# A change to a kernel

A Trainium2 kernel in Tile. Each change is traced through the code before it is run; then its result is given, and at the end why.

## The inputs

From the reference program:

~~~python
D_MODEL = 1024
BATCH = 1
SEQ = 512
DEPTH = 1
HEAD_DIM = 64
N_HEADS = 8
N_KV_HEADS = 2
GROUP = N_HEADS // N_KV_HEADS
WINDOW = 128
BLOCK = 128
ATTN_SCALE = HEAD_DIM ** -0.5
ATTN_WIDTH = N_HEADS * HEAD_DIM
KV_WIDTH = N_KV_HEADS * HEAD_DIM
CONV_GROUPS = 8
CONV_WIDTH = CONV_GROUPS * 64
CONV_K = 3
IN_WIDTH = ATTN_WIDTH + 2 * KV_WIDTH + 3 * CONV_WIDTH + 2 * D_MODEL
D_FF = 2816
FFN_CONV_K = 3
NORM_EPS = 1e-5
HEAD_DIM_2 = D_MODEL // 16
NSA_HEADS = 6
NSA_KV_GROUPS = 2
NSA_HPG = NSA_HEADS // NSA_KV_GROUPS
CMP_BLOCK = 32
CMP_STRIDE = 16
CMP_HIDDEN = 2 * HEAD_DIM_2
SLC_BLOCK = 64
SLC_TOPN = 16
WINDOW_2 = 512
NSA_QBLOCK = 64
FORCE_BONUS = 1000.0
NEG_BIG = -1e30
LB_FLOOR = 1e-30
SB_HEADS = 4
SB_QBLOCK = 128
HG_HEADS = 6
HG_KDIM = HEAD_DIM_2
HG_VDIM = HEAD_DIM_2
HG_CHUNK = 64
NUM_BUCKETS = 32
MAX_DISTANCE = 128
D_NSA = NSA_HEADS * HEAD_DIM_2
D_KV = NSA_KV_GROUPS * HEAD_DIM_2
D_SB = SB_HEADS * HEAD_DIM_2
D_HG = HG_HEADS * HG_VDIM
LN_EPS = 1e-5
def setup_inputs(seed=0):
    out = dict(first_inputs(seed))
    for name, value in second_inputs(seed + 1).items():
        if name != "x":
            out[name + "_2"] = value
    return out
def setup_inputs(seed=0):
    import zlib
    import numpy as np
    out = dict(_drawn_inputs(seed))
    spreads = {}
    factors = {'sinks': 8.0,
     'ffn_norm': 3.853,
     'cmp_pos_2': 8.0,
     'w_ck1_2': 5.496,
     'w_ck2_2': 5.618,
     'hg_norm_w_2': 5.923,
     'ln_b_2': 2.667,
     'rel_bias_2': 5.353}
    for name, (base, spread) in spreads.items():
        noise = np.random.default_rng([zlib.crc32(name.encode()), seed]).standard_normal(out[name].shape)
        drawn = base * np.exp(spread * noise) if base else spread * noise
        out[name] = jnp.asarray(drawn.astype(out[name].dtype))
    for name, factor in factors.items():
        out[name] = (out[name] * factor).astype(out[name].dtype)
    return out
~~~

## The kernel

This version passes the check below. Parts that the changes do not touch are left out, as marked.

~~~python
import math
from contextlib import ExitStack
import numpy as np
import concourse.bass as bass
import concourse.tile as tile
from concourse import mybir
from concourse._compat import with_exitstack
F32 = mybir.dt.float32
F32R = mybir.dt.float32r
BF16 = mybir.dt.bfloat16
U8 = mybir.dt.uint8
AF = mybir.ActivationFunctionType
ALU = mybir.AluOpType
AX = mybir.AxisListType
P = 128
T = 512
D = 1024
KT = 8
NEG = -1e30
ALPHA = 2.0 ** 0.25
NFF = 22
SM = {}
_off = 0
for _n, _w in (
    ("mix", 8), ("ffn", 8), ("fin", 8), ("bin", 34), ("cw", 12), ("fcw", 132),
    ("sink", 8), ("pos", 32), ("hgn", 3), ("lb", 3),
):
    SM[_n] = (_off, _w)
    _off += _w
SMW = _off
CM = {}
_off = 0
for _n, _w in (
    ("ident", 128), ("bones", 128), ("ntri", 128), ("m8", 128),
    ("band", 256), ("valid", 1),
):
    CM[_n] = (_off, _w)
    _off += _w
CMW = _off
IN2 = {}
for _n, _c in (("nq", 3), ("kc", 0), ("vc", 0), ("ks", 0), ("vs", 0), ("kw", 0), ("vw", 0), ("bq", 2), ("bk", 2),
               ("bv", 2), ("gq", 3), ("gf", 3), ("gi", 3), ("z", 8)):
    for _i in range(max(_c, 1)):
        IN2[(_n, _i) if _c else _n] = len(IN2)
WARM = 10
RATE_A = [0.593, 0.587, 0.591, 0.741, 0.778]
RATE_B = [0.318, 0.367, 0.286, 0.332, 0.497]
ORDER = [('gf', 0), ('gq', 0), 'kc', ('gi', 0), 'ng', 'vc', ('nq', 0), ('gf', 1), ('gq', 1), ('nq', 2), 'kw', 'ks', 'vs', ('bq', 0), ('gi', 1), ('gf', 2), 'vw', ('bk', 0), ('nq', 1), ('bv', 0), ('gq', 2), ('gi', 2), ('bq', 1), ('bk', 1), ('bv', 1)]
SEQ = [('g', 0), ('g', 1), ('b', 0), ('g', 2), ('b', 1)]
KORD = [6, 5, 7, 0, 3, 1, 4, 2]
ORDER += [("z", _c) for _c in KORD]
@with_exitstack
def tile_net(ctx, tc, a, out):
    nc = tc.nc
    V, A, G, TE = nc.vector, nc.scalar, nc.gpsimd, nc.tensor
    PSUM = bass.MemoryType.PSUM
    cp = ctx.enter_context(tc.tile_pool(name="cp", bufs=1))
    wp = ctx.enter_context(tc.tile_pool(name="wp", bufs=2))
    xp = ctx.enter_context(tc.tile_pool(name="xp", bufs=16))
    hp = ctx.enter_context(tc.tile_pool(name="hp", bufs=1))
    qp = ctx.enter_context(tc.tile_pool(name="qp", bufs=8))
    dp = ctx.enter_context(tc.tile_pool(name="dp", bufs=1, space=bass.MemoryType.DRAM))
    pm = ctx.enter_context(tc.tile_pool(name="pm", bufs=1, space=PSUM))
    count = [0]
    def nm(s):
        count[0] += 1
        return f"{s}{count[0]}"
    SLOTS = {"r": 8, "np": 20, "gp": 8, "hk": 8, "lv": 6, "bi": 6, "nk": 8, "dk": 4}
    def tl(tag, d=F32):
        return hp.tile([P, T], d, tag=tag, name=nm(tag), bufs=SLOTS[tag])
    def xt(d=F32R):
        return xp.tile([P, T], d, tag="x", name=nm("x"))
    def rt(d=F32):
        return tl("r", d)
    turn = [0]
    def wk(d=F32):
        turn[0] += 1
        return tl("dk" if turn[0] % 3 == 0 else "nk", d)
    def of(tag):
        return lambda d=F32: tl(tag, d)
    def small(w):
        return qp.tile([P, w], F32, tag=f"q{w}", name=nm("q"), bufs={6: 1, 8: 4, 20: 4, 32: 2, 192: 2, 64: 2}.get(w, 6))
    PB = {"m": 2, "ga": 2, "gb": 2, "oa": 1, "ob": 1}
    banks = {t: [] for t in PB}
    def bank(tag):
        t = pm.tile([P, T], F32, tag=tag, name=nm("p" + tag), bufs=PB[tag])
        banks[tag].append(t.name)
        return t
    def freed(tag, n):
        left, found = set(banks[tag][:-n][-PB[tag]:]), []
        for i in reversed(nc.cur_bb.bb.instructions):
            if not left:
                break
            if i.engine != mybir.EngineType.PE:
                read = {z.bass_ap.tensor.name for z in i.ins if hasattr(z, "bass_ap")} & left
                if read:
                    left -= read
                    found.append(i.name)
        return found
    def stt(o, i0, s, i1, op0, op1):
        V.scalar_tensor_tensor(o, i0, s, i1, op0, op1)
    def tt(o, i0, i1, op):
        V.tensor_tensor(o, i0, i1, op)
    def mm(o, l, r, start=True, stop=True):
        return TE.matmul(o, l, r, start=start, stop=stop)
    def run(products, after=()):
        with tc.high_priority(offset=1000):
            for p in products:
                i = p().ins
                for z in after:
                    tc.add_manual_dep(i, z if isinstance(z, str) else z.ins.name, mybir.DependencyInfo(
                        mybir.DependencyClass.Sync, mybir.DependencyReason.DATA), reason="run")
    def later(*a):
        return lambda: mm(*a)
    done = set()
    act6 = []
    def need(*keys):
        while not all(k in done for k in keys):
            yield None
    def paced(g, rate):
        for c in g:
            yield c if c is None else c / rate
    def paced2(g, rate):
        while True:
            try:
                c = next(g)
            except StopIteration as e:
                return e.value
            yield c if c is None else c / rate
    def drive(*tasks):
        live = [[0.0, rate, g] for g, rate in tasks]
        while live:
            for t in sorted(live, key=lambda z: z[0]):
                try:
                    c = next(t[2])
                except StopIteration:
                    live.remove(t)
                    break
                if c is not None:
                    t[0] += c / t[1]
                    break
            else:
                raise RuntimeError("nothing can go on")
    def raw_tile():
        return wp.tile([P, 8, P], F32, tag="raw", name=nm("raw"), bufs=2)
    def fetch(src, nk, w=P):
        raw = raw_tile()[:, :nk, :w]
        nc.sync.dma_start(raw, src)
        return raw
    def split_w(raw, cuts=(0, 8)):
        nk, w = raw.shape[1], raw.shape[2]
        wh = wp.tile([P, 8, P], F32R, tag="wh", name=nm("wh"), bufs=2)[:, :nk, :w]
        wl = wp.tile([P, 8, P], F32R, tag="wl", name=nm("wl"), bufs=2)[:, :nk, :w]
        with tc.high_priority(offset=100):
            for c0, c1 in zip(cuts, cuts[1:]):
                c = slice(c0, min(c1, nk))
                A.copy(wh[:, c], raw[:, c])
                tt(wl[:, c], raw[:, c], wh[:, c].bitcast(F32), ALU.subtract)
        return wh, wl
    class Weights:
        def __init__(self, srcs):
            self.srcs, self.raw, self.w, self.n = srcs, [], [], 0
        def ahead(self, loads, splits):
            while len(self.raw) < min(loads, len(self.srcs)):
                self.raw.append(fetch(*self.srcs[len(self.raw)]))
            while len(self.w) < min(splits, len(self.raw)):
                self.w.append(split_w(self.raw[len(self.w)]))
        def take(self):
            n = self.n
            self.n += 1
            self.ahead(n + 4, n + 2)
            return self.w[n]
    def dense(ws, xs, use, pre=None, tag="m", rows=P, hold=None):
        ps = bank(tag)[:rows]
        k, c = 0, 0
        while k < len(xs):
            wh, wl = ws.take()
            for n in range(wh.shape[1]):
                xh, xl = xs[k]
                mm(ps, wh[:, n], xh, k == 0, False)
                mm(ps, wh[:, n], xl, False, False)
                mm(ps, wl[:, n], xh, False, k == len(xs) - 1)
                k += 1
                c += 1
                if c == 2:
                    c = 0
                    yield 1.3
        if hold is not None and pre is None:
            hold.append((use, ps))
        else:
            if pre:
                pre()
            for u, p in hold or ():
                u(p)
            use(ps)
        yield 0.65 * c
    def alt(n):
        return ("m", "oa", "m", "ob")[n % 4]
    def split(src, scale=None, new=None):
        h, l = new(F32R), new(F32R)
        if scale is None:
            A.copy(h, src)
            tt(l, src, h.bitcast(F32), ALU.subtract)
        else:
            A.activation(h, src, AF.Copy, scale=scale)
            stt(l, src, scale, h.bitcast(F32), ALU.mult, ALU.subtract)
        return h, l
    def last_act():
        return next(i for i in reversed(nc.cur_bb.bb.instructions) if i.engine == mybir.EngineType.Activation)
    def act_set(name):
        tc.keep_in_program_order(A.preload_act_table_set(name))
    def rsqrt(ms, dst, wk=wk):
        y = wk()
        if not act6:
            act_set("natural_log_exp_and_others")
        A.activation(y, ms, AF.Ln)
        A.activation(y, y, AF.Exp, scale=-0.5)
        t = wk()
        tt(t, y, y, ALU.mult)
        tt(t, t, ms, ALU.mult)
        V.tensor_scalar(t, t, -0.5, 1.5, ALU.mult, ALU.add)
        tt(dst, y, t, ALU.mult)
    def rms_scale(sq, dst):
        ps = bank("gb")
        for n, s in enumerate(sq):
            mm(ps, ones, s, n == 0, n == len(sq) - 1)
        ms = wk()
        V.tensor_scalar(ms, ps, 1.0 / D, 1e-5, ALU.mult, ALU.add)
        rsqrt(ms, dst)
    class Squares:
        def __init__(self):
            self.acc = None
        def add(self, src):
            s = wk()
            A.activation(s, src, AF.Square)
            if self.acc is None:
                self.acc = s
            else:
                G.tensor_tensor(self.acc, self.acc, s, ALU.add)
    def rs_tile(n):
        return cp.tile([P, T], F32, tag="rs", name=n, bufs=1)
    smt = cp.tile([P, SMW], F32, tag="smt", name="smt")
    nc.sync.dma_start(smt, a["small"])
    W1 = Weights([(a["w_in"][n], 8) for n in range(34)])
    raw = raw_tile()
# ... lines 246 to 258 left out
    cst = cp.tile([P, CMW], F32, tag="cst", name="cst")
    nc.sync.dma_start(cst, a["const"])
    def S(n, i=0, w=None):
        o, full = SM[n]
        return smt[:, o + i:o + i + (full if w is None else w)]
    def C(n):
        o, w = CM[n]
        return cst[:, o:o + w]
    ident = C("ident")
    def const_col(v):
        t = cp.tile([P, 1], F32, tag=nm("cc"), name=nm("cc"))
        G.memset(t, v)
        return t
    one = const_col(1.0)
    eps = const_col(1e-5 / (ALPHA * ALPHA))
    ones = cp.tile([P, P], F32, tag="ones", name="ones")
# ... lines 275 to 296 left out
    def scaled(ps, r, dst=None):
        t = wk() if dst is None else dst
        tt(t, ps, r, ALU.mult)
        return t
    bh = cp.tile([P, 34], F32, tag="bh", name="bh")
    V.tensor_scalar(bh, S("bin"), 0.5, None, ALU.mult)
    b8 = cp.tile([P, 4], F32, tag="b8", name="b8")
    V.tensor_scalar(b8, S("bin", 0, 4), 0.125, None, ALU.mult)
    def to_nat(src, dst, tag="ga"):
        ps = bank(tag)
        for i in range(4):
            TE.transpose(ps[:, i * P:(i + 1) * P], src[:, i * P:(i + 1) * P], ident)
        A.copy(dst, ps)
    def split_q(t, new):
        q = [new(F32R), new(F32R)]
        for g in range(2):
            h, o = slice(64 * g, 64 * g + 64), slice(64 - 64 * g, 128 - 64 * g)
            A.copy(q[g][h], t[h])
            tt(q[g][o], t[h], q[g][h].bitcast(F32), ALU.subtract)
        return q
    def split_k(t, new, newl=None):
        k, low = [new(F32R), new(F32R)], [(newl or new)(F32R) for _ in range(2)]
        for g in range(2):
            h, o = slice(64 * g, 64 * g + 64), slice(64 - 64 * g, 128 - 64 * g)
            A.copy(k[g][h], t[h])
            A.copy(k[g][o], t[h])
            for x in (h, o):
                tt(low[g][x], t[h], k[g][h].bitcast(F32), ALU.subtract)
        return k, low
    def scores(o, q, k, g, qc, kc):
        mm(o, q[g][:, qc], k[0][g][:, kc], True, False)
        mm(o, q[g][:, qc], k[1][g][:, kc], False, True)
# ... lines 329 to 373 left out
    def in_proj():
        hold = []
        for n in range(34):
            yield from dense(W1, xs, use_in(n), (lambda: rms_scale(sq[:1], rstd1)) if n == 1 else None,
                             alt(n) if n < 4 else "m", hold=hold if n < 2 else None)
# ... lines 379 to 412 left out
    def softmax_b(j, ip, sbs, lo):
# ... lines 414 to 432 left out
        return todo, ends
    def softmax_c(po, held):
        todo = []
        for i, sblk, hh, w, first, last in held[0][0] + held[1][0]:
            r = 64 * hh
            todo.append(later(po[r:r + 64, i * P:(i + 1) * P], vn[:, sblk * P + r:sblk * P + r + 64], w, first, last))
        run(todo, held[0][1] + held[1][1])
        yield 2.0
# ... lines 441 to 443 left out
        held = []
        prev = None
        for un in units + [None]:
# ... lines 447 to 482 left out
    def use_out(e):
        def use(ps):
            xr = wk()
            nc.sync.dma_start(xr, a["xT"][e])
            hs[e] = rt()
            tt(hs[e], ps, xr, ALU.add)
            hn[e] = split(hs[e], S("ffn", e, 1), xt)
            sqs.add(hs[e])
        return use
    for e in range(8):
        drive((dense(Wo, merged, use_out(e), tag=alt(e)), 1.0))
# ... lines 494 to 515 left out
    d1 = dp.tile([6, 1024], F32, tag="d1", name="d1")
    d2 = dp.tile([6, 128, 1024], F32, tag="d2", name="d2")
# ... lines 518 to 524 left out
        br = wk()
# ... lines 526 to 535 left out
    def use_down(e):
        def use(ps):
            tt(hs[e], ps, hs[e], ALU.add)
            x2[e] = split(hs[e], S("fin", e, 1), xt)
            sqs.add(hs[e])
        return use
    for e in range(8):
        drive((dense(Wd, hid, use_down(e), tag=alt(e)), 1.0))
    rstd3 = rs_tile("rs3")
    rcol = cp.tile([P, 4], F32, tag="rcol", name="rcol")
    lbs = cp.tile([P, 24], F32, tag="lbs", name="lbs")
    L = S("lb")
    def lower_bounds():
        tt(lbs[:, 0:3], L, L, ALU.subtract)
        tc.keep_in_program_order(A.activation(lbs[:, 0:3], lbs[:, 0:3], AF.Exp))
        V.reciprocal(lbs[:, 3:6], lbs[:, 0:3])
        tt(lbs[:, 3:6], lbs[:, 0:3], lbs[:, 3:6], ALU.mult)
        tt(lbs[:, 6:9], lbs[:, 3:6], lbs[:, 3:6], ALU.subtract)
        V.tensor_scalar(lbs[:, 9:12], lbs[:, 6:9], 1e-30, 2.0 ** 50, ALU.max, ALU.mult)
        A.activation(lbs[:, 9:12], lbs[:, 9:12], AF.Ln)
        V.tensor_scalar(lbs[:, 9:12], lbs[:, 9:12], -50.0 * math.log(2.0), None, ALU.add)
        V.tensor_scalar(lbs[:, 12:15], lbs[:, 6:9], -1.0, 1.0, ALU.mult, ALU.add)
        A.activation(lbs[:, 15:18], lbs[:, 12:15], AF.Ln)
        tt(lbs[:, 18:21], lbs[:, 15:18], lbs[:, 9:12], ALU.subtract)
    def norm3():
        act_set("natural_log_exp_and_others")
        act6.append(1)
        rms_scale([sqs.acc], rstd3)
        lower_bounds()
    W2 = Weights([(a["w_gate"], 8, 18) if key == "ng" else (a["w_in_2"][IN2[key]], 8) for key in ORDER])
    cmi = cp.tile([P, 2, P], U8, tag="cmi", name="cmi")
    cmf = tl("nk")[:, 0:256]
    nc.sync.dma_start(cmf, a["cmask"])
    G.tensor_copy(cmi, cmf.rearrange("p (m t) -> p m t", m=2))
    pr = {}
    mixed = [None] * 8
    outs = [None] * 8
    rmask = cp.tile([P, T], BF16, tag="rmask", name="rmask")
    G.memset(rmask, 1.0)
    G.memset(rmask.rearrange("p (n w) -> p n w", w=64)[:, :, 0:1], 0.0)
    trir = cp.tile([P, 3, P], F32R, tag="trir", name="trir")
    A.copy(trir[:, 0], C("ntri"))
    A.activation(trir[:, 1], ones, AF.Copy, scale=-1.0)
    A.copy(trir[:, 2], ident)
    dk, hk, nk, np_ = of("dk"), of("hk"), of("nk"), of("np")
    def pairs(t):
        return t.rearrange("p (n w) -> p n w", w=2)
    def forget(c, f):
# ... lines 584 to 586 left out
        A.activation(e, e, AF.Exp, scale=-1.0)
        A.activation(e, e, AF.Ln, bias=one)
        stt(e, f, 0.0, e, ALU.min, ALU.subtract)
        k = tl("gp")
        tt(k, e, f, ALU.subtract)
        A.activation(k, k, AF.Exp, bias=l1)
        mx = dk()
        V.tensor_scalar(mx, e, l1, la, ALU.add, ALU.max)
        A.activation(e, e, AF.Abs, bias=dl)
        A.activation(e, e, AF.Exp, scale=-1.0)
        A.activation(e, e, AF.Ln, bias=one)
# ... lines 598 to 601 left out
    def nearest(c, v):
        k, q, b = pr["gk", c], pr["gq", c], pr["gb", c]
        s0, s1 = dk(), dk()
        tt(s0, q, k, ALU.mult)
# ... lines 606 to 612 left out
        mm(p1[:, 0:256], C("bones"), u)
        o = rt()
        tt(o, p0, v, ALU.mult)
        tt(w, p1[:, 0:256], pairs(v)[:, :, 0], ALU.mult)
        tt(pairs(o)[:, :, 1], pairs(o)[:, :, 1], w, ALU.add)
        pr["go", c] = o
    gate = cp.tile([P, 4, 18], F32, tag="gate", name="gate")
    def gates2(ps):
        t = dk()[0:18]
        stt(t, ps, -1.0, rstd3[0:18], ALU.mult, ALU.mult)
        V.tensor_scalar(t, t, 80.0, None, ALU.min)
        gps = bank("gb")
        for i in range(4):
            TE.transpose(gps[:, 18 * i:18 * i + 18], t[:, i * P:(i + 1) * P], ident[0:18, 0:18])
        A.activation(gate.rearrange("p i h -> p (i h)"), gps[:, 0:72], AF.Exp)
        V.tensor_scalar(gate, gate, 1.0, None, ALU.add)
        V.reciprocal(gate, gate)
        g0 = gate[:, 0].rearrange("p (h b) -> p h b", b=3)[:, :, 0]
        V.tensor_scalar(g0, g0, C("valid"), None, ALU.mult)
    def use2(key):
        kind, c = (key, None) if isinstance(key, str) else key
        def use(ps):
            if kind == "gf":
                forget(c, scaled(ps, rstd3, dk()))
            elif kind == "gq":
                pr[key] = scaled(ps, rstd3, tl("gp"))
            elif kind == "gi":
                v = scaled(ps, rstd3, dk())
                t = tl("gp")
                to_nat(v, t)
                pr[key] = t
                nearest(c, v)
            elif kind in ("vs", "vw", "bv"):
                t = tl("gp" if kind == "bv" else "np")
                to_nat(scaled(ps, rstd3, dk()), t, "ga" if kind == "bv" else "gb")
                pr[key] = t
            elif kind in ("kc", "vc"):
                pr[key] = scaled(ps, rstd3, nk())
            elif kind == "nq":
                t = dk()
                stt(t, ps, 0.125, rstd3, ALU.mult, ALU.mult)
                pr[key] = split_q(t, of("np"))
            elif kind in ("ks", "kw"):
                pr[key] = split_k(scaled(ps, rstd3, dk()), of("np"))
            elif kind == "bq":
                t = dk()
                stt(t, ps, 0.125, rstd3, ALU.mult, ALU.mult)
                pr[key] = split_q(t, of("gp"))
            elif kind == "bk":
                pr[key] = split_k(scaled(ps, rstd3, dk()), of("np"), of("r"))
            elif kind == "ng":
                gates2(ps)
            else:
                z = scaled(ps, rstd3, dk())
                th = dk() if outs[c] else tl("gp")
                A.activation(th, z, AF.Abs)
                A.activation(th, th, AF.Exp, scale=-1.0)
                A.activation(th, th, AF.Ln, bias=one)
                stt(th, z, 0.0, th, ALU.min, ALU.subtract)
                A.activation(th, th, AF.Exp)
                tt(th, th, z, ALU.mult)
                pr[key] = th
            done.add(key)
        return use
    def finish(n):
        th, o = pr["z", n], outs[n]
        tt(th, th, o, ALU.mult)
        mixed[n] = split(th, 1.0 / ALPHA, of("lv") if n > 4 else of("bi") if n < 3 else of("gp"))
    def token_scale():
        ps = bank("gb")
        for i in range(4):
            mm(ps[:, 2 * i:2 * i + 2], rstd3[0:1, i * P:(i + 1) * P], ones[0:1, 0:2])
        V.tensor_copy(rcol, ps[:, 0:8].rearrange("p (i c) -> p i c", c=2)[:, :, 0])
    def in_proj2():
        for n, key in enumerate(ORDER):
            yield from dense(W2, x2, use2(key), norm3 if n == 0 else None,
                             "m" if n > 3 else alt(n), 18 if key == "ng" else P)
            if n == 4:
                token_scale()
        done.add("proj")
    def finishing(ns):
        for n in ns:
            while outs[n] is None or ("z", n) not in done:
                yield None
            finish(n)
            yield 0
    bias = []
    def load_bias():
        for h in range(6):
            t = tl("bi")
            nc.sync.dma_start(
                t, bass.AP(tensor=d2a.tensor, offset=d2a.offset + h * 128 * 1024 + 127, ap=[[1023, 128], [1, 512]])
            )
            bias.append(t)
    biasc = []
    def load_biasc():
        for i in range(4):
            if i % 2 == 0:
                t = tl("np")
                G.memset(t, NEG)
            v = t[:, 256 * (i % 2):256 * (i % 2) + 186].rearrange("p (h n) -> p h n", h=6)
            biasc.append(v)
            for h in range(6):
                n = 31 - 8 * (3 - i)
                o = 31 + 128 * (3 - i)
                G.tensor_copy(v[:, h, 0:n], bias[h][:, o:o + 16 * (n - 1) + 1:16])
    def blocks(name, w1name, w2name):
        w1 = [np_().rearrange("p (k h) -> p k h", k=4) for _ in range(4)]
        for n in range(4):
            nc.sync.dma_start(w1[n], a[w1name][:, 4 * n:4 * n + 4])
        w2 = small(64)
        nc.sync.dma_start(w2, a[w2name])
        yield from need(name)
        src = pr[name]
        blks = [np_(), np_()]
        pos = S("pos").rearrange("p (r j) -> p r j", r=2)
        for n in range(2):
            G.memset(blks[n][:, 496:512], 0.0)
            blk = blks[n][:, 0:496].rearrange("p (j n) -> p j n", j=8)
            for g in range(2):
                s = src[64 * g:64 * g + 64]
                for par in range(2):
                    v = bass.AP(tensor=s.tensor, offset=s.offset + par + 16 * n,
                                ap=[list(s.ap[0]), [2, 8], [16, 31]])
                    last = V.tensor_tensor(
                        blk[64 * par:64 * par + 64, :, 31 * g:31 * g + 31], v,
                        pos[64 * g:64 * g + 64, par, 8 * n:8 * n + 8].unsqueeze(2).to_broadcast([64, 8, 31]), ALU.add,
                    )
        yield 0
        return w1, w2, blks, last
    kc2 = cp.tile([P, 2, 64], F32R, tag="kc2", name="kc2")
    vcn = [cp.tile([P, 2, 64], F32, tag=f"vcn{h}", name=f"vcn{h}") for h in range(3)]
    pcT = []
    def compressed():
        for h in range(3):
            G.memset(vcn[h].rearrange("p g d -> p (g d)"), 0.0)
        load_biasc()
        wk1, wk2, bk, e0 = yield from blocks("kc", "w_ck1", "w_ck2")
        wv1, wv2, bv, e1 = yield from blocks("vc", "w_cv1", "w_cv2")
        ps = bank("gb")
        todo = []
        for k in range(16):
            c = slice(62 * (k % 8), 62 * (k % 8) + 64)
            for r, w1, blks in ((0, wk1, bk), (64, wv1, bv)):
                todo.append(later(ps[r:r + 64, 0:P], blks[k // 8][:, c], w1[k // 4][:, k % 4], k == 0, k == 15))
        run(todo, [e0, e1])
        xy = np_()
        x, y, yT = (xy[:, P * n:P * n + P] for n in range(3))
        A.copy(x, ps[:, 0:P])
        tt(y, x, x, ALU.mult)
        V.tensor_scalar(y, y, 0.044715, 1.0, ALU.mult, ALU.add)
        tt(y, y, x, ALU.mult)
        V.tensor_scalar(y, y, -2.0 * math.sqrt(2.0 / math.pi), 80.0, ALU.mult, ALU.min)
        A.activation(y, y, AF.Exp)
        V.tensor_scalar(y, y, 1.0, None, ALU.add)
        V.reciprocal(y, y)
        tt(y, y, x, ALU.mult)
        yield 2.0
        ps = bank("gb")
        TE.transpose(ps[:, 0:P], y, ident)
        A.copy(yT, ps[:, 0:P])
        ps = bank("gb")
        for g in range(2):
            for r in (0, 64):
                mm(ps[r:r + 64, 32 * g:32 * g + 31], wk2, yT[:, 31 * g:31 * g + 31])
        kv = ps[:, 0:64].rearrange("p (g n) -> p g n", g=2)[:, :, 0:31]
        A.copy(kc2[:, :, 0:31], kv)
        tt(kc2[:, :, 31:62], kv, kc2[:, :, 0:31].bitcast(F32), ALU.subtract)
        yield 0.3
# ... lines 782 to 785 left out
        for h in range(3):
            A.copy(vcn[h][32 * h:32 * h + 31], ps[32 * h:32 * h + 31, 0:128])
        yield 0.5
        yield from need("ng", ("nq", 0), ("nq", 1), ("nq", 2))
        for i in range(4):
            pc = small(192)
# ... lines 792 to 794 left out
            for g in range(2):
                for h in range(3):
                    n = 64 * (3 * g + h)
                    mm(ps[:, n:n + 62], pr["nq", h][g][:, i * P:(i + 1) * P], kc2[:, g, 0:62])
            sv = ps[:, 0:384].rearrange("p (h n) -> p h n", h=6)
            tt(pv, sv[:, :, 0:31], biasc[i], ALU.add)
            tt(pv, pv, sv[:, :, 31:62], ALU.add)
            V.tensor_reduce(st[:, 0:6], pv, AX.X, ALU.max)
            tt(pv, pv, st[:, 0:6].unsqueeze(2).to_broadcast([P, 6, 31]), ALU.subtract)
            A.activation(pv, pv, AF.Exp)
            V.tensor_reduce(st[:, 6:12], pv, AX.X, ALU.add)
            V.reciprocal(st[:, 6:12], st[:, 6:12])
            tt(st[:, 6:12], st[:, 6:12], gate[:, i].rearrange("p (h b) -> p h b", b=3)[:, :, 0], ALU.mult)
            tt(pv, pv, st[:, 6:12].unsqueeze(2).to_broadcast([P, 6, 31]), ALU.mult)
            G.memset(pc.rearrange("p (h n) -> p h n", n=32)[:, :, 31:32], 0.0)
            yield 0.7
            ps = bank("gb")
            for g in range(2):
                TE.transpose(ps[0:96, g * P:(g + 1) * P], pc[:, 96 * g:96 * g + 96], ident)
            if i % 2 == 0:
                pch = tl("np")
            o = pch[:, 256 * (i % 2):256 * (i % 2) + 256]
            A.copy(o[0:96], ps[0:96, 0:256])
            pcT.append(o.rearrange("p (g t) -> p g t", g=2))
            yield 0.3
    def nsa_a(j, i, br):
        Wd_ = (i + 1) * P
        st = small(16)
        pbs = []
        for g in range(2):
            h = 3 * g + j
            s = bank("gb")
            scores(s[:, 0:Wd_], pr["nq", j], pr[("ks", "kw")[br]], g, slice(i * P, (i + 1) * P), slice(0, Wd_))
            pb = nk()
            V.tensor_tensor_reduce(
                pb[:, 0:Wd_], s[:, 0:Wd_], bias[h][:, T - Wd_:T], 1.0, -3e38, ALU.add, ALU.max, st[:, g:g + 1]
            )
            pbs.append(pb)
        V.tensor_scalar(st[:, 2:4], st[:, 0:2], -1.0, None, ALU.mult)
        for g in range(2):
            A.activation(
                pbs[g][:, 0:Wd_], pbs[g][:, 0:Wd_], AF.Exp, bias=st[:, 2 + g:3 + g], accum_out=st[:, 4 + g:5 + g]
            )
        V.reciprocal(st[:, 6:8], st[:, 4:6])
        gv = gate[:, i].rearrange("p (g h b) -> p g h b", g=2, b=3)[:, :, j, 1 + br]
        tt(st[:, 8:10], st[:, 6:8], gv, ALU.mult)
        for g in range(2):
            V.tensor_scalar(pbs[g][:, 0:Wd_], pbs[g][:, 0:Wd_], st[:, 8 + g:9 + g], None, ALU.mult)
        return pbs
    def nsa_b(j, i, br, pbs):
        Wd_ = (i + 1) * P
        pts, ends = [], []
        for g in range(2):
            ps = bank("gb")
            for b in range(i + 1):
                TE.transpose(ps[:, b * P:(b + 1) * P], pbs[g][:, b * P:(b + 1) * P], ident)
            pT = nk()
            ends.append((V.tensor_copy if g == 0 else A.copy)(pT[:, 0:Wd_], ps[:, 0:Wd_]))
            pts.append(pT)
        yield 0.25 * (i + 1)
        return pts, ends
    def nsa_c(j, i, po, held):
        todo, ends = [], []
        for g in range(2):
            todo.append(later(po[64 * g:64 * g + 64, i * P:(i + 1) * P], vcn[j][0:96, g],
                              pcT[i][0:96, g], True, False))
        for br, (pts, e) in enumerate(held):
            vn_ = pr[("vs", "vw")[br]]
            ends += e
            for b in range(i + 1):
                for g in range(2):
                    r = 64 * g
                    todo.append(later(po[r:r + 64, i * P:(i + 1) * P], vn_[:, b * P + r:b * P + r + 64],
                                      pts[g][:, b * P:(b + 1) * P], False, br == 1 and b == i))
        run(todo, ends)
        yield 0.32 * (i + 1)
    def sparse():
        yield from paced(compressed(), RATE_B[0])
        yield from need("ks", "kw", "vs", "vw")
        prev = None
        po = None
        held = []
        for un in [(j, i, br) for j in range(3) for i in range(4) for br in range(2)] + [None]:
            new = nsa_a(*un) if un else None
            rate = RATE_B[1 + un[0]] if un else RATE_B[4]
            yield 0.3 * (un[1] + 1) / rate if un else 0
            if prev:
                (j, i, br), pbs = prev
                if (i, br) == (0, 0):
                    po = bank("ob")
                held.append((yield from paced2(nsa_b(j, i, br, pbs), rate)))
                if br == 1:
                    yield from paced(nsa_c(j, i, po, held), rate)
                    held = []
                if (i, br) == (3, 1):
                    o = rt()
                    A.copy(o, po)
                    outs[j] = o
            prev = (un, new)
    ZP = [(0, 0), (1, 0), (2, 0), (1, 384)]
    ZW = [512, 512, 256]
    def strict(t, o):
        return G.affine_select(t[:, o:o + P], t[:, o:o + P], [[1, P]], ALU.is_gt, 0.0, base=0, channel_multiplier=-1)
    def sticks(cs):
        for c in cs:
            yield from need(("bq", c), ("bk", c), ("bv", c))
            q, k, vn_ = pr["bq", c], pr["bk", c], pr["bv", c]
            po = bank("oa")
            both, ends = [], []
            for hh in range(2):
                t2, s2 = hk(), hk(F32R)
                zs = [tl("lv"), tl("lv"), t2[:, 0:256]]
                es = [dk(), dk(), t2[:, 256:512]]
                sh = [hk(F32R), hk(F32R), s2[:, 0:256]]
                sl = [hk(F32R), hk(F32R), s2[:, 256:512]]
                for b in range(3):
                    zb = bank("ga")
                    for jb in range(4):
                        if ZP[jb][0] == b:
                            o = ZP[jb][1]
                            zo, kc = zb[:, o:o + T - jb * P], slice(jb * P, (jb + 1) * P)
                            mm(zo, k[0][hh][:, kc], q[hh][:, jb * P:T], True, False)
                            mm(zo, k[1][hh][:, kc], q[hh][:, jb * P:T], False, True)
                    z, e = zs[b], es[b]
                    A.copy(z, zb[:, :ZW[b]])
                    A.activation(e, z, AF.Abs)
                    A.activation(e, e, AF.Exp, scale=-1.0)
                    A.activation(e, e, AF.Ln, bias=one)
                    stt(e, z, 0.0, e, ALU.max, ALU.add)
                    for jb in range(4):
                        if ZP[jb][0] == b:
                            strict(e, ZP[jb][1])
                    A.copy(sh[b], e)
                    tt(sl[b], e, sh[b].bitcast(F32), ALU.subtract)
                    yield 0.8
                for b in range(3):
                    cb = bank("ga")
                    for jb in range(4):
# ... lines 933 to 935 left out
                        for jj in range(jb, 4):
                            b2, o2 = ZP[jj]
                            n2 = T - jj * P
                            w = trir[:, 0 if jj == jb else 1]
                            mm(cb[:, o + n - n2:o + n], w, sh[b2][:, o2:o2 + n2], jj == jb, False)
                            mm(cb[:, o + n - n2:o + n], w, sl[b2][:, o2:o2 + n2], False, jj == 3)
                    tt(zs[b], zs[b], cb[:, :ZW[b]], ALU.add)
                    A.activation(zs[b], zs[b], AF.Exp)
# ... lines 944 to 951 left out
            for i in range(4):
                for jb in range(i + 1):
                    b, o = ZP[jb]
                    oo = o + (i - jb) * P
                    for hh in range(2):
                        r = 64 * hh
                        todo.append(later(po[r:r + 64, i * P:(i + 1) * P], vn_[:, jb * P + r:jb * P + r + 64],
                                          both[hh][b][:, oo:oo + P], jb == 0, jb == i))
            run(todo, ends)
            yield 3.6
            o = rt()
            A.copy(o, po)
            outs[3 + c] = o
    def recurrence(cs):
        for c in cs:
            yield from need(("gf", c), ("gq", c), ("gi", c))
            yield from recurrence_pair(c, pr["gq", c], pr["gk", c], pr["gb", c], pr["gi", c])
    def recurrence_pair(c, q, k, b, vn_):
        def level(m):
            nb = T // (2 * m)
            def view(t):
                return t.rearrange("p (n w) -> p n w", w=2 * m)
            d = hk()
            tt(view(d), view(b), view(b)[:, :, m - 1:m].to_broadcast([P, nb, 2 * m]), ALU.subtract)
            A.activation(view(d)[:, :, :m], view(d)[:, :, :m], AF.Exp, scale=-1.0)
            A.activation(view(d)[:, :, m:], view(d)[:, :, m:], AF.Exp)
            kq = tl("lv")
            tt(view(kq)[:, :, :m], view(d)[:, :, :m], view(k)[:, :, :m], ALU.mult)
            tt(view(kq)[:, :, m:], view(d)[:, :, m:], view(q)[:, :, m:], ALU.mult)
            return kq
        def ch(t):
            return t.rearrange("p (n w) -> p n w", w=64)
        R = [slice(0, 64), slice(64, 128)]
# ... lines 985 to 987 left out
        A.activation(d, d, AF.Exp, scale=-1.0)
# ... lines 989 to 1013 left out
        for hh, z, l, s, n, t in todo:
            w, x, m = (l, l, n) if l is not None else (k64, q64, 64)
            parts.append(later(pb[hh][z:z + n, t:t + m], w[R[hh], s:s + n], x[R[hh], t:t + m]))
        run(parts, free)
# ... lines 1018 to 1039 left out
        def v4(t):
            return t.rearrange("p (a n w) -> p a n w", a=2, w=64)
# ... lines 1042 to 1059 left out
        for hh in range(2):
            y1.append(hk())
            A.copy(y1[hh], x1[hh])
        yield 1.8
        t2 = hk()
# ... lines 1065 to 1068 left out
        for hh in range(2):
            y2.append(t2[:, 256 * hh:256 * hh + 256])
            ends.append(A.copy(y2[hh], x1[hh][:, 0:256]))
        yield 1.0
        po = bank("oa")
        todo = []
        for i in range(4):
            parts = []
            for hh in range(2):
# ... lines 1078 to 1083 left out
                ][i])
            for n in range(len(parts[0])):
                for hh in range(2):
                    J, rhs = parts[hh][n]
                    todo.append(later(po[R[hh], i * P:(i + 1) * P], vn_[:, J * P + 64 * hh:J * P + 64 * hh + 64], rhs,
                                      n == 0, n == len(parts[0]) - 1))
        run(todo, ends)
        yield 2.5
        o = pr["go", c]
        tt(o, po, o, ALU.add)
        s = hk()
        A.activation(s, o, AF.Square)
        ps = bank("ga")
        mm(ps, C("bones"), s)
        ms = hk()
        V.tensor_scalar(ms, ps, 1.0 / 64, 1e-6, ALU.mult, ALU.add)
        rr = hk()
        rsqrt(ms, rr, hk)
        stt(o, o, S("hgn", c, 1), rr, ALU.mult, ALU.mult)
        outs[5 + c] = o
        yield 0.9
    def stream_a():
        for (kind, c), r in zip(SEQ, RATE_A):
            yield from paced((recurrence if kind == "g" else sticks)([c]), r)
    load_bias()
    drive((in_proj2(), 1.0), (stream_a(), 1.0), (sparse(), 1.0), (finishing(KORD), 1.0))
    wo = {}
    def load_out(half):
        for n, k in enumerate(KORD):
            rv = raw_tile()[:, 0:4].rearrange("p a b -> p (a b)")
            nc.sync.dma_start(rv, a["w_out_2"][half, k])
            wo[half, k] = split(rv, None, of("np") if half == 0 else xt if n < 6 else of("hk"))
    load_out(0)
    x2t = [[None] * 2 for _ in range(4)]
    for half in range(2):
        ps = [bank(t) for t in (("ga", "ga", "oa", "ob"), ("m", "m", "gb", "gb"))[half]]
        for k in range(4):
            h, l = x2[4 * half + k]
            for i in range(4):
                mm(ps[i][:, k * P:(k + 1) * P], h[:, i * P:(i + 1) * P], trir[:, 2], True, False)
                mm(ps[i][:, k * P:(k + 1) * P], l[:, i * P:(i + 1) * P], trir[:, 2], False, True)
        for i in range(4):
            x2t[i][half] = nk()
            with tc.high_priority(offset=100):
                A.activation(x2t[i][half], ps[i], AF.Copy, scale=rcol[:, i:i + 1])
    load_out(1)
    lng, lnb = (raw_tile().rearrange("p a b -> p (a b)") for _ in range(2))
# ... lines 1131 to 1134 left out
    def product(ps, n, half, i, c=slice(0, T)):
        mh, ml = (z[:, i * P:(i + 1) * P] for z in mixed[KORD[n]])
        wh, wl = (z[:, c] for z in wo[half, KORD[n]])
        mm(ps, mh, wh, n == 0, False)
        mm(ps, ml, wh, False, False)
        mm(ps, mh, wl, False, n == 7)
    def add(ps, half, i, c=slice(0, T)):
        y = x2t[i][half][:, c]
        tt(y, ps, y, ALU.add)
        V.bn_stats(bns[i][:, seen[i]:seen[i] + 6], y)
        seen[i] += 6
    po = [bank(t) for t in ("ga", "ga", "oa", "ob")]
    for n in range(KT):
        for i in range(4):
            product(po[i], n, 0, i)
    for i in range(4):
        add(po[i], 0, i)
    for i in range(4):
        for c, t in ((slice(0, T), alt(i)),) if i < 3 else ((slice(0, 256), "ob"), (slice(256, T), "gb")):
            ps = bank(t)[:, 0:c.stop - c.start]
            for n in range(KT):
# ... lines 1156 to 1170 left out
def _bucket(rel):
    n = np.maximum(rel, 0)
    large = 16 + (np.log(np.maximum(n, 1).astype(np.float32) / np.float32(16))
                  / np.float32(math.log(8.0)) * np.float32(16)).astype(np.int32)
    return np.where(n < 16, n, np.clip(large, 0, 31))
# ... lines 1176 to 1201 left out
def _cols(v):
    return v.reshape(-1, P).T
def _blocks(w):
    k, n = w.shape
    return w.reshape(k // P, P, n // P, P).transpose(2, 1, 0, 3)
def _layout(i):
    pair = lambda step: np.concatenate([np.r_[64 * j:64 * j + 64, 64 * (j + step):64 * (j + step) + 64] for j in range(step)])
    q1 = pair(4)
    cin = [q1, 512 + np.arange(256)]
# ... lines 1211 to 1218 left out
    off = np.cumsum([0, 384, 128, 128, 128, 128, 128, 128, 18, 384, 256, 256, 256, 256, 384, 384, 384, 384])
    nq, kc, vc, ks, vs, kw, vw, ng, nz, bq, bk, bv, bz, gq, gf, gi, gz = off[:-1]
    r = np.arange
    cin2 = np.concatenate([
        nq + q2, kc + r(128), vc + r(128), ks + r(128), vs + r(128), kw + r(128), vw + r(128),
        bq + r(256), bk + r(256), bv + r(256), gq + r(384), gf + r(384), gi + r(384),
        nz + q2, bz + r(256), gz + r(384),
    ])
# ... lines 1227 to 1240 left out
    up = _blocks(i["w_up"][0])
    br = np.concatenate([_blocks(i["w_attn_branch"][0][q1]), _blocks(i["w_conv_branch"][0])], axis=2)
    wo2 = i["w_out_2"][0][rmix]
    return {
# ... lines 1245 to 1248 left out
        "w_in": _blocks(w_in[:, cin]),
        "w_br": br,
        "w_out": _blocks(i["w_out"][0]),
        "w_up": np.stack([up[:NFF], up[NFF:]], axis=1).reshape(2 * NFF, P, KT, P),
        "w_down": _blocks(i["w_down"][0]),
        "w_in_2": _blocks(w_in2[:, cin2]),
        "w_gate": w_in2[:, ng:ng + 18].reshape(KT, P, 18).transpose(1, 0, 2),
        "w_ck1": i["w_ck1_2"][0].reshape(16, P, P).transpose(1, 0, 2), "w_ck2": i["w_ck2_2"][0],
        "w_cv1": i["w_cv1_2"][0].reshape(16, P, P).transpose(1, 0, 2), "w_cv2": i["w_cv2_2"][0],
# ... lines 1258 to 1260 left out
def kernel(**inputs):
# ... lines 1262 to 1265 left out
    for name, v in _layout({k: np.asarray(v) for k, v in inputs.items()}).items():
        v = np.ascontiguousarray(v)
        arrays[f"in_{name}"] = v
        aps[name] = nc.dram_tensor(f"in_{name}", v.shape, mybir.dt.from_np(v.dtype), kind="ExternalInput").ap()
    out = nc.dram_tensor("out_0_dram", (T, D), F32, kind="ExternalOutput").ap()
# ... lines 1271 to 1275 left out
~~~

## The check

Each version is built for the chip and then run in the instruction-level simulator with its race detector on. The run must end, and the outputs must be finite and agree with the reference within bounds. A version can fail by a data race, a semaphore race, a deadlock, NaN or inf, wrong values, a read of memory that it has not written, or a refusal by the build. The simulator fills memory that was never written with NaN and refuses most reads of bytes that still belong to an earlier tile. Tile gives a tile its slot at its first write; tiles of one tag take their slots in the order in which the code first writes them, while other ready work may be reordered; a deadlock over slots is found when the kernel is built. The race detector takes semaphore waits and drains, with what follows from them, as order. Queue order serves between TensorE's matmuls and transposes, except in the row-tile case below; on another engine it does not order a compute instruction's write after an earlier compute instruction's read, whatever the distance. It also counts as data races, when nothing orders them, two engines on one PSUM bank and 32-partition quadrant, reads included; two matmuls from different row tiles of one tiling mode into one bank and quadrant; and two Pool instructions in which different Q7 cores both read or both write the same 16 partitions, the cores being counted from each operand's start partition. A wait on an engine's compute instruction covers its earlier compute instructions. Most reads of SBUF or PSUM bytes last written under another tensor's name are refused, padding included.

## Change 1, to the kernel above

~~~diff
--- before.py
+++ after.py
@@ -43,11 +43,13 @@
     for _i in range(max(_c, 1)):
         IN2[(_n, _i) if _c else _n] = len(IN2)
 WARM = 10
-RATE_A = [0.593, 0.587, 0.591, 0.741, 0.778]
-RATE_B = [0.318, 0.367, 0.286, 0.332, 0.497]
-ORDER = [('gf', 0), ('gq', 0), 'kc', ('gi', 0), 'ng', 'vc', ('nq', 0), ('gf', 1), ('gq', 1), ('nq', 2), 'kw', 'ks', 'vs', ('bq', 0), ('gi', 1), ('gf', 2), 'vw', ('bk', 0), ('nq', 1), ('bv', 0), ('gq', 2), ('gi', 2), ('bq', 1), ('bk', 1), ('bv', 1)]
-SEQ = [('g', 0), ('g', 1), ('b', 0), ('g', 2), ('b', 1)]
-KORD = [6, 5, 7, 0, 3, 1, 4, 2]
+ORDER = [("gf", 0), ("gq", 0), ("gi", 0), "ng", "kc", "vc", ("nq", 0), ("nq", 1), ("nq", 2), "ks", "vs", "kw", "vw",
+         ("gf", 1), ("gq", 1), ("gi", 1), ("bq", 0), ("bk", 0), ("bv", 0), ("gf", 2), ("gq", 2), ("gi", 2),
+         ("bq", 1), ("bk", 1), ("bv", 1)]
+SEQ = [("g", 0), ("g", 1), ("b", 0), ("g", 2), ("b", 1)]
+PLAN = {("g", 0): (3, 9), ("g", 1): (16, 20), ("b", 0): (19, 24), ("g", 2): (23, 28), ("b", 1): (27.5, 32.5),
+        "c": (6, 12.5), ("n", 0): (13, 19.5), ("n", 1): (19.5, 26), ("n", 2): (26, 32.5)}
+KORD = [5, 6, 3, 0, 1, 7, 4, 2]
 ORDER += [("z", _c) for _c in KORD]
 @with_exitstack
 def tile_net(ctx, tc, a, out):
@@ -117,16 +119,40 @@
     def need(*keys):
         while not all(k in done for k in keys):
             yield None
-    def paced(g, rate):
-        for c in g:
-            yield c if c is None else c / rate
-    def paced2(g, rate):
-        while True:
+    def in_step(clock, *streams):
+        now = 0.0
+        live = [[g, 0.0, work, first, last] for g, work, first, last in streams]
+        running = True
+        while running or live:
+            moved = False
+            for s in sorted(live, key=lambda s: s[3] + (s[4] - s[3]) * s[1] / s[2]):
+                g, did, work, first, last = s
+                if running and now < first + (last - first) * did / work:
+                    break
+                try:
+                    c = next(g)
+                except StopIteration:
+                    live.remove(s)
+                    moved = True
+                    break
+                if c is None:
+                    if did == 0:
+                        s[3] = max(first, min(now, last - 1.0))
+                    continue
+                s[1] += c
+                moved = True
+                break
+            if moved:
+                continue
+            if not running:
+                raise RuntimeError("nothing can go on")
             try:
-                c = next(g)
-            except StopIteration as e:
-                return e.value
-            yield c if c is None else c / rate
+                c = next(clock)
+                while c is None:
+                    c = next(clock)
+                now += c / 5.2
+            except StopIteration:
+                running = False
     def drive(*tasks):
         live = [[0.0, rate, g] for g, rate in tasks]
         while live:
@@ -724,7 +750,7 @@
         nc.sync.dma_start(w2, a[w2name])
         yield from need(name)
         src = pr[name]
-        blks = [np_(), np_()]
+        blks = [nk(), nk()]
         pos = S("pos").rearrange("p (r j) -> p r j", r=2)
         for n in range(2):
             G.memset(blks[n][:, 496:512], 0.0)
@@ -756,7 +782,7 @@
             for r, w1, blks in ((0, wk1, bk), (64, wv1, bv)):
                 todo.append(later(ps[r:r + 64, 0:P], blks[k // 8][:, c], w1[k // 4][:, k % 4], k == 0, k == 15))
         run(todo, [e0, e1])
-        xy = np_()
+        xy = nk()
         x, y, yT = (xy[:, P * n:P * n + P] for n in range(3))
         A.copy(x, ps[:, 0:P])
         tt(y, x, x, ALU.mult)
@@ -817,6 +843,7 @@
             A.copy(o[0:96], ps[0:96, 0:256])
             pcT.append(o.rearrange("p (g t) -> p g t", g=2))
             yield 0.3
+        done.add("cmp")
     def nsa_a(j, i, br):
         Wd_ = (i + 1) * P
         st = small(16)
@@ -868,29 +895,25 @@
                                       pts[g][:, b * P:(b + 1) * P], False, br == 1 and b == i))
         run(todo, ends)
         yield 0.32 * (i + 1)
-    def sparse():
-        yield from paced(compressed(), RATE_B[0])
-        yield from need("ks", "kw", "vs", "vw")
+    def sparse(j):
+        yield from need("ks", "kw", "vs", "vw", "cmp", *((("nsa", j - 1),) if j else ()))
         prev = None
-        po = None
         held = []
-        for un in [(j, i, br) for j in range(3) for i in range(4) for br in range(2)] + [None]:
-            new = nsa_a(*un) if un else None
-            rate = RATE_B[1 + un[0]] if un else RATE_B[4]
-            yield 0.3 * (un[1] + 1) / rate if un else 0
+        po = bank("ob")
+        for un in [(i, br) for i in range(4) for br in range(2)] + [None]:
+            new = nsa_a(j, *un) if un else None
+            yield 0.3 * (un[0] + 1) if un else 0
             if prev:
-                (j, i, br), pbs = prev
-                if (i, br) == (0, 0):
-                    po = bank("ob")
-                held.append((yield from paced2(nsa_b(j, i, br, pbs), rate)))
+                (i, br), pbs = prev
+                held.append((yield from nsa_b(j, i, br, pbs)))
                 if br == 1:
-                    yield from paced(nsa_c(j, i, po, held), rate)
+                    yield from nsa_c(j, i, po, held)
                     held = []
-                if (i, br) == (3, 1):
-                    o = rt()
-                    A.copy(o, po)
-                    outs[j] = o
             prev = (un, new)
+        o = rt()
+        A.copy(o, po)
+        outs[j] = o
+        done.add(("nsa", j))
     ZP = [(0, 0), (1, 0), (2, 0), (1, 384)]
     ZW = [512, 512, 256]
     def strict(t, o):
@@ -1102,11 +1125,17 @@
         stt(o, o, S("hgn", c, 1), rr, ALU.mult, ALU.mult)
         outs[5 + c] = o
         yield 0.9
-    def stream_a():
-        for (kind, c), r in zip(SEQ, RATE_A):
-            yield from paced((recurrence if kind == "g" else sticks)([c]), r)
     load_bias()
-    drive((in_proj2(), 1.0), (stream_a(), 1.0), (sparse(), 1.0), (finishing(KORD), 1.0))
+    plan = [((recurrence if kind == "g" else sticks)([c]), 12.6 if kind == "g" else 13.2, *PLAN[kind, c])
+            for kind, c in SEQ]
+    def chain(n):
+        if n:
+            yield from need(("plan", n - 1))
+        yield from plan[n][0]
+        done.add(("plan", n))
+    in_step(in_proj2(), *((chain(n), *plan[n][1:]) for n in range(len(SEQ))),
+            (compressed(), 6.8, *PLAN["c"]), *((sparse(j), 14.2, *PLAN["n", j]) for j in range(3)),
+            (finishing(KORD), 1.0, len(ORDER) - 8.0, len(ORDER) + 0.0))
     wo = {}
     def load_out(half):
         for n, k in enumerate(KORD):
~~~

### Trace

1. The diff, hunk by hunk.
 - Constants: RATE_A and RATE_B go, PLAN comes. ORDER and KORD are permuted: z keys now run 5, 6, 3, 0, 1, 7, 4, 2.
 - `paced`/`paced2` become `in_step`, a trace-time interleaver.
 - `blocks`: `blks` move from np to nk. `xy` moves from np to nk.
 - `compressed` ends with `done.add("cmp")`.
 - `sparse` becomes one generator per j, with `po = bank("ob")` taken at its start.
 - The drive call becomes `in_step` with chained g/b units, compressed, three sparse streams and finishing.
 - No semaphore is hand written. The affected resources include slots of np, nk, gp, lv, bi, dk, r and bank ob.

2. Clock. `dense` yields 1.3 four times for 8 chunks, which is 5.2, and `now += c / 5.2`. Key n of ORDER therefore spans now n to n+1, and its `use` runs at the next pull, at now = n+1. Indices: kc 4, vc 5, nq 6 to 8, ks 9, vs 10, kw 11, vw 12, bq0/bk0/bv0 16 to 18, bq1/bk1/bv1 22 to 24, z5 25, z6 26, z3 27, z0 28, z1 29, z7 30, z4 31, z2 32. `len(ORDER)` is 33.

3. Can `in_step` itself stall? A stream whose target lies ahead breaks the loop and the clock moves. A stream that yields None is passed over. After the clock ends, `running` is False and the targets no longer hold streams back. Dependencies are acyclic: chain(n) on chain(n-1), sparse(j) on "cmp" and sparse(j-1), finishing on outs and z. The RuntimeError is not reached.

4. np, 20 slots. At now 6 compressed takes 2 (biasc) and 8 (w1). vc is done on the next clock pull and the w1 readers are emitted then, before nq0 at 7. Afterwards nq 6, ks 4, vs 1, kw 4, vw 1 make 16, biasc 2 and pch 2 make 20. bk0 at 18 comes after compressed (12.5), so 16+2+2 = 20. bk1 at 24 comes after b0's score products, whose unit starts near 20. It fits.

5. nk, 8 slots. kc, vc, four `blks` and `xy` make 7 at now 6. `cmf` is read by the early Pool copy and released. The sparse streams use nk only after "cmp". The moved `blks` are F32 [P, 512] as before. `bass.AP` reads of pr["kc"] are unchanged, and columns 496:512 still get the memset while 0:496 get the additions. Every byte of `blks[...][:, c]` up to 62*7+64 = 498 is written.

6. ob bank, one slot. sparse(j) begins after ("nsa", j-1), and `A.copy(o, po)` of the earlier j precedes it. `alt(n)` with n > 3 is not used in in_proj2. The first write, in `nsa_c`, has start True for each range. Closed.

7. bi, 6 slots. The six bias tiles are live. `finish(0)` at 29 takes two; bias[0] and bias[3] were last read by sparse(0), which ends by about 19.5. `finish(1)` at 30 follows sparse(1), ending near 26. `finish(2)` follows sparse(2), since it needs outs[2]. It fits.

8. gp, 8 slots. At 25: b0's three are dead near 24, g2 holds four, b1 holds three. Later b1's three, mixed[3]'s two, and th of z4 make 6. It fits.

9. lv, 6 slots. Writers on the printed lines: `level` (`kq = tl("lv")`), sticks (`zs = [tl("lv"), tl("lv"), t2[:, 0:256]]`) and `mixed[n] = split(th, 1.0 / ALPHA, of("lv") if n > 4 ...)`. The mixed tiles live until `product`, after the whole drive. Question: does any lv user still come after the first finish calls?
 - Before: in the old `drive`, stream a counts only its own work, about 99 in all by the RATE_A divisors. While blocked its clock does not advance, so when bv1 is done at 25*5.2 = 130 it lags and runs all of b1 before z keys go on. So no mixed lv tile was taken before b1's zs. That resolves why 6 slots sufficed.
 - After: the finishing stream has first = 25 and yields 0, so its `did` stays 0. At 26 z5 is done and outs[5] exists: `finish(5)` takes 2 lv. At 27 z6 is done and outs[6] exists from g1 (16 to 20): `finish(6)` takes 2 more. Four slots are now held to the end.
 - PLAN gives ("b", 1) (27.5, 32.5), and its chain also waits for g2. So b1 starts after both finishes.

10. b1 by hand. hh = 0: `A.copy(z, zb...)` first-writes zs[0] and zs[1], so lv holds 4+2 = 6. hh = 1: zs[0] first-writes a seventh lv tile. It needs a release.
 - mixed[5] and mixed[6] are later read only in `product`, and its half 1 products for i = 1 wait for the one `oa` bank, which `add` frees only once `po[2]` is complete; that needs all mixed tiles, mixed[4] included, which needs outs[4] from b1. That is no way out.
 - hh = 0's zs: todo reads `both[hh][b][:, oo:oo + P]` for both hh after the hh loop, one `run` interleaving hh 0 and 1 per i. The lines that fill `both` are left out. The printed shape supports it being zs: indexed by b with the same ZP offsets, while the exponentials are left in `zs[b]`.
 - The hh 0 reads at i = 3 are issued on TensorE behind hh 1 reads at i = 0, and `run(todo, ends)` adds dependencies on `ends`. Thus hh 0's release waits for hh 1's values, which wait for the slot: a cycle.

11. Could the scheduler dodge this by first-writing b1's tiles before mixed[5]? Tiles of one tag are first written in code order, and finish(5) and finish(6) come earlier in code. Their inputs are ready without b1, so they do take the slots. Finish(7) near 31 would only tighten it. During g2, finish(5) at 26 also shares lv with `level` tiles, but the consumer lines are partly left out; no claim rests there.

12. Races. Dependencies on tiles are generated by the framework, and only the trace order and the tag of `blks` and `xy` changed. `last` in `blocks` still feeds `run(todo, [e0, e1])`. No new unordered access appears.

13. Weighing. The only fault found is the lv demand of 8 tiles (four mixed, four zs) against 6 slots, on every schedule, with the one reservation that `both` is filled on unseen lines. It would be met at build time, before any value or race. The forecast is a slot deadlock.

Verdict before the run: it deadlocks (chance of passing: 12 in 100).

### Result

The version deadlocked.

~~~text
DeadlockException: Deadlock detected!
Tile lv1568_8315 (needed by I-8326, InstTensorCopy from kernel.py::942) is waiting for a slot of tag 'lv' of pool 'hp' (bufs=6); all of that tag's slots are held by lv1455_7840, lv1456_7841, lv1494_8001, lv1495_8002, lv1522_8094, lv1523_8095.
Tile pga1589_8405 (needed by I-8406, InstMatmult from kernel.py::107) is waiting for a slot of tag 'ga' of pool 'pm' (bufs=2); all of that tag's slots are held by pga1576_8323, pga1581_8352.
Tile pm1606_8513 (needed by I-8518, InstMatmult from kernel.py::107) is waiting for a slot of tag 'm' of pool 'pm' (bufs=2); all of that tag's slots are held by pm1555_8249, pm1586_8380.
Tile pob1651_8702 (needed by I-8709, InstMatmult from kernel.py::107) is waiting for a slot of tag 'ob' of pool 'pm' (bufs=1); all of that tag's slots are held by pob1447_7811.
Tile x1665_8789 (needed by I-8791, InstTensorCopy from kernel.py::228) is waiting for a slot of tag 'x' of pool 'xp' (bufs=16); all of that tag's slots are held by x820_4419, x821_4420, x833_4511, x834_4512, x846_4604, x847_4605, x859_4697, x860_4698, x872_4790, x873_4791, x885_4883, x886_4884, x898_4976, x899_4977, x906_5059, x907_5060.
Tile raw1670_8799 (needed by I-8800, InstDMACopy from kernel.py::1143) is waiting for a slot of tag 'raw' of pool 'wp' (bufs=2); all of that tag's slots are held by raw1664_8787, raw1667_8793.
If the tiles on a line above must be live at the same time, raise bufs= for their tag or give some of them another tag.
  line 1300, in kernel: with tile.TileContext(nc) as tc:
~~~

## Trying a fix

Steps 9 and 10 already found it: lv1455, lv1456, lv1494 and lv1495 fit finish(5) and finish(6), lv1522 and lv1523 the hh 0 zs, and lv1568 the seventh. The four held pieces need another tag; np has room then.

~~~diff
--- before.py
+++ after.py
@@ -704,5 +704,5 @@
         th, o = pr["z", n], outs[n]
         tt(th, th, o, ALU.mult)
-        mixed[n] = split(th, 1.0 / ALPHA, of("lv") if n > 4 else of("bi") if n < 3 else of("gp"))
+        mixed[n] = split(th, 1.0 / ALPHA, of("lv") if n > 6 else of("np") if n > 4 else of("bi") if n < 3 else of("gp"))
     def token_scale():
         ps = bank("gb")
~~~

lv then peaks at four zs plus the two pieces of mixed[7], six. In np, nq2, ks, kw, vs, vw, pch and bk1 make 16 near 26; nq1 may add two, and is last read before finish(6) at 27. Later load_out(0) takes 16 beside the four pieces, exactly 20. The risks are an np user on a left-out line and a later fault that b1 hid; r and gp count within eight. Chance of passing: 83 in 100.

The patched version passed the check.

The run confirms that with the pieces of `mixed[5]` and `mixed[6]` in `np` the build ends and the values agree; the patched version was not run on a chip. It cures the fault and leaves the change's `PLAN` and its order of tracing as they are, but uses the four `np` slots that were spare near 26. "need another tag" is too strong: holding `finish(5)` and `finish(6)` back until b1's `zs` are traced, as before the change, would be another way, while raising `"lv": 6`, to 10 if the two pieces of `mixed[7]` are counted beside the eight tiles of step 13, would need space taken from other tags. The count for `gp` guessed at left-out lines, such as where `pr["gb", c]` is made.

## Why change 1 failed

The rule that decides is in the check and in the message: tiles of one tag are first written in code order, and a tile gets no slot while all of its tag's slots are held. Here the holders wait, through `product` and the joint `run` of `sticks`, for work behind the tile that asks. Before the change the lagging stream a ran all of ("b", 1) before any z key went on, so its `zs` never met a finished piece in `lv`.

On a chip. The build stops while the instructions are being ordered, so no program exists and nothing reaches a chip.

The trace in hindsight. Steps 9 and 10 decided it, and both hold; so does the sum of step 13, four mixed and four `zs` against 6. Step 10 rested on the left-out filling of `both`, marked there as a reservation; the result supports it, since the hh 0 tiles are still held when hh 1 asks. Step 11 left the consumers of `level` in g2 open; the holders come in adjacent pairs, while `level` takes an `hk` before its single `lv`, so likely no `level` tile holds a slot. The passing run of the patched version bears out that the np, nk, gp, bi and ob demands of steps 4 to 8 raise no deadlock, though it does not prove each count; the `ob` line of the message was likely queued behind the `lv` wait.

To carry over. When a change lets finishing work run while other units are still being traced, add up each tag's tiles that live to the end plus the peak of any later unit on that tag, above all when the long-lived tiles' reader needs that unit's output.
